# A change to a kernel

A Trainium2 kernel in raw Bass. Each change is traced through the code before it is run; then its result is given, and at the end why.

## The inputs

From the reference program:

~~~python
D_MODEL = 1024
BATCH = 1
SEQ = 256
DEPTH = 1
N_MIXERS = 4
EPS = 1e-6
CONV_WIDTH = 31
HGRN_EXPAND = 128
HGRN_HEADS = D_MODEL // HGRN_EXPAND
HGRN_CHUNK = 64
POOL_WINDOWS = (2, 4, 8, 16)
POOL_GROUPS = len(POOL_WINDOWS)
POOL_DIM = D_MODEL // POOL_GROUPS
SB_HEADS = 16
SB_HEAD_DIM = D_MODEL // SB_HEADS
SB_BLOCK = 128
MOE_GROUPS = 4
MOE_EXPERTS_PER_GROUP = 8
MOE_EXPERTS = MOE_GROUPS * MOE_EXPERTS_PER_GROUP
MOE_TOP_K = 2
MOE_HIDDEN = D_MODEL // 2
MOE_BLOCK = 128
DEPTH_2 = 2
N_A = DEPTH_2 // 2
N_B = DEPTH_2 - N_A
H_A = 16
NOPE_A = 64
ROPE_A = 32
V_A = 64
Q_LORA = 768
KV_LORA = 256
WIDTH_A = H_A * V_A
QBLOCK = 128
H_B = 16
HD_B = 64
WIDTH_B = H_B * HD_B
MOBA_BLOCK = 256
MOBA_TOPK = 3
QCHUNK = 8
THETA = 10000.0
LN_EPS = 1e-5
RMS_EPS = 1e-6
ALPHA = (2 * DEPTH_2) ** 0.25
BETA = (8 * DEPTH_2) ** (-0.25)
_drawn_inputs = setup_inputs
def setup_inputs(seed=0):
    out = dict(first_inputs(seed))
    for name, value in second_inputs(seed + 1).items():
        if name != "x":
            out[name + "_2"] = value
    return out
def setup_inputs(seed=0):
    import zlib
    import numpy as np
    out = dict(_drawn_inputs(seed))
    spreads = {}
    factors = {'ada_b': 3.007,
     'norm_mix_g': 5.403,
     'conv_b_in': 8.0,
     'conv_b_dw': 7.356,
     'conv_ln_g': 4.909,
     'conv_ln_b': 6.692,
     'moe_b_rg': 8.0,
     'moe_b_re': 8.0,
     'mla_q_norm_2': 8.0,
     'mla_kv_norm_2': 8.0}
    for name, (base, spread) in spreads.items():
        noise = np.random.default_rng([zlib.crc32(name.encode()), seed]).standard_normal(out[name].shape)
        drawn = base * np.exp(spread * noise) if base else spread * noise
        out[name] = __import__('jax').numpy.asarray(drawn.astype(out[name].dtype))
    for name, factor in factors.items():
        out[name] = (out[name] * factor).astype(out[name].dtype)
    return out
~~~

## The kernel

This version passes the check below. Parts that the changes do not touch are left out, as marked.

~~~python
from contextlib import ExitStack
import numpy as np
import concourse.bass as bass
from concourse import mybir
ALU = mybir.AluOpType
ACT = mybir.ActivationFunctionType
F32 = mybir.dt.float32
I32 = mybir.dt.int32
AX = mybir.AxisListType
P = 128
T = 256
NT = T // P
D = 1024
KD = D // P
TAPS = 31
EXPERTS = 32
GROUPS = 4
PER_GROUP = EXPERTS // GROUPS
CHOICES = GROUPS + EXPERTS
HIDDEN = 512
KF = HIDDEN // P
SLOTS_A = 2 * T
WIN = 64
PADDED = SLOTS_A + WIN
NOWHERE = SLOTS_A
BIG = 1e30
EPS = 1e-6
LN_EPS = 1e-5
ALPHA = 4 ** 0.25
HEADS = 16
NOPE, ROPE = 64, 32
QK = NOPE + ROPE
HD = 64
KQ = 768 // P
KKV = 256 // P
SCALE_A = QK ** -0.5
SCALE_B = HD ** -0.5
SLOT = 4096
RING = 9
RING_C = 7
BODY = 3
LOOPS = EXPERTS // BODY
PEELED = EXPERTS - LOOPS * BODY
PE_TAPS = 7
DIAGS = 8
SPLIT = 640
ROWS_AT = 13
GATES_AT = 13
C_IDENT, C_ONES = 0, P
R_STRICT, R_IOTA = 0, P
R_IOTA32 = R_IOTA
R_IOTA2 = P + SLOTS_A
R_COLS = 2 * P + SLOTS_A
A_MASK, A_COS, A_SIN = 0, T, 2 * T
A_COLS = 3 * T
B_COLS = 2 * T
# ... lines 57 to 59 left out
COL = {}
# ... lines 61 to 67 left out
PAR = _at + TAPS * KD
DW_ROWS = TAPS * KD // 2
def two_blocks(nc, A, out):
    with ExitStack() as ctx:
        def sb(name, shape, dt=F32):
            return ctx.enter_context(nc.sbuf_tensor(name, shape, dt))
        sems = {}
        def sem(name):
            if name not in sems:
                sems[name] = ctx.enter_context(nc.semaphore(name))
            return sems[name]
        R0 = RING * SLOT
        R = R0 + KD * T
        arena = sb("arena", [P, R + 13312])
        consts = sb("consts", [P, 2 * P])
        par = sb("par", [P, PAR])
# ... lines 84 to 87 left out
        ps = [ctx.enter_context(nc.psum_tensor(f"bank{i}", [P, 512], F32)) for i in range(8)]
        def area(off, k, n):
            return arena[:, off:off + k * n].rearrange("p (k n) -> p k n", k=k)
        ident = consts[:, C_IDENT:C_IDENT + P]
        ones = consts[:, C_ONES:C_ONES + P]
        def col(name, j=0):
            return par[:, COL[name] + j:COL[name] + j + 1]
# ... lines 95 to 102 left out
        y = area(R + 8432, KD, T)
        sg = area(R + 10480, 4, T)
        diag = area(R + 11504, DIAGS, P)
        rows = area(R + 12528, 4, P)
        cact = area(R + 13040, KD, 32)
        ada_rows = arena[:, R + 12528:R + 13040]
        std = arena[:, R + 6144:R + 6144 + T]
        scaled = x_tok.rearrange("p a b -> p (a b)").rearrange("p (k n) -> p k n", k=KD)
        h2 = area(R + 4608, KD, T)
        h2_tok = area(R + 6656, NT, D)
        small = arena[:, R + 9216:R + 10240]
        sel = area(R + 10240, NT, SLOTS_A)
        rc = arena[:, R + 12528:R + 12528 + R_COLS]
        wr = arena[:, R + 8704:R + 8704 + KD * CHOICES].rearrange("p (k n) -> p k n", k=KD)
        logit_rows = small[0:CHOICES, 640:640 + T]
        xg = area(R, KD, PADDED)
        xw = [area(R + 4608 + b * KD * WIN, KD, WIN) for b in range(BODY)]
        weighted = [area(R + 6144 + b * NT * P, NT, P) for b in range(BODY)]
        silu_g = arena[0:WIN, R + 6912:R + 6912 + HIDDEN]
        hid = arena[0:WIN, R + 7424:R + 7424 + HIDDEN]
        turned_e = [arena[:, R + 10240 + b * 512:R + 10752 + b * 512] for b in range(BODY)]
        hid_t = [a[:, 0:KF * WIN].rearrange("p (f n) -> p f n", f=KF) for a in turned_e]
        comb = [a[:, KF * WIN:512] for a in turned_e]
        y_e = arena[:, R + 11776:R + 12288]
        qh = area(RING_C * SLOT, HEADS, T)
        kh = area((RING_C + 1) * SLOT, HEADS, T)
        cq = area(R, KQ + KKV, T)
        gate = area(R + 2048, KD, T)
        v = area(R + 4096, NT, D)
        o = area(R + 6144, KD, T)
        sq2 = o
        raw = area(R + 6144, 4, 2 * T)
        prob = area(R + 8192, 4, 3 * P)
        prob_t = area(R + 9728, 4, 3 * P)
        ac = arena[:, R + 11264:R + 11264 + A_COLS]
        std2 = arena[:, R + 12032:R + 12288]
        smin = area(R + 12288, 4, 2)
        ssum = area(R + 12296, 4, 2)
# ... lines 141 to 149 left out
        def slot(s, k=KD, n=512):
            return arena[:, s * SLOT:s * SLOT + k * n].rearrange("p (k n) -> p k n", k=k)
        use, fills, reads = {}, [0] * 8, [0] * 8
        def plan(name, b, readers=1, counted=1):
            use[name] = (b, fills[b], reads[b], reads[b] + readers)
            fills[b] += counted
            reads[b] += readers
# ... lines 157 to 164 left out
            plan(("glu_g", j), 2 * (j % 2) + 1)
        for pair in range(KD // 2):
            plan(("conv", pair), 4 + pair % 2, readers=2, counted=0)
        for g in (1, 2):
            plan(("ada", g), 5 + g)
            plan(("mod", g), g - 1)
        plan("mean1", 6, readers=0)
        plan("var1", 7)
        for j in range(KD):
            plan(("proj1", j), j % 4)
        plan("ms2", 7)
        plan("logit_rows", 4)
        plan("logit", 5)
        for t in range(NT):
            for half in range(2):
                plan(("h2tok", t, half), 2 * t + half)
        plan("rank", 4, 1)
        for j in range(KD):
            plan(("gather", j), j % 4)
        BEFORE_EXPERTS = list(reads)
        for n in range(4):
            plan(("acc", n), 4 + n, readers=2, counted=0)
        plan("ms3", 7)
        for j in range(KQ + KKV):
            plan(("cq", j), j % 4)
        plan("msq", 7)
        plan("mskv", 6)
        plan("krope", 4)
        for j in range(KD // 2):
            plan(("gate", 0, j), j % 4)
        for t in range(NT):
            for n in range(2):
                plan(("v1", t, n), 2 * t + n)
        for g in range(HEADS // 4):
            plan(("kn", g), g % 4, readers=2)
        for g in range(HEADS // 4):
            plan(("qn", g), g % 2, readers=2)
            plan(("qr", g), 2 + g % 2)
        for layer in (0, 1):
# ... lines 204 to 211 left out
            for i in range(HEADS + 3):
                if i < HEADS:
                    plan(("s", layer, i), i % 2)
                if 0 <= i - 2 < HEADS:
                    plan(("pt", layer, i - 2), 2 + i % 2)
                if 0 <= i - 3 and (i - 3) % 2 == 0:
                    plan(("o", layer, (i - 3) // 2), 4 + (i - 3) // 2 % 2)
            for t in range(NT):
# ... lines 220 to 229 left out
        def may_fill(pe, name):
            b, _, before, _ = use[name]
            if before:
                pe.wait_ge(sem(f"bank{b}_read"), before)
            return ps[b]
        def filled(eng, name):
            b, n, _, _ = use[name]
            eng.wait_ge(sem(f"bank{b}_full"), n + 1)
            return ps[b]
        def full(name):
            return sem(f"bank{use[name][0]}_full")
        def read(name):
            return sem(f"bank{use[name][0]}_read")
        def moved(eng, name):
            b, _, _, after = use[name]
            eng.wait_ge(sem(f"bank{b}_read"), after)
        def partly_moved(eng, name, n):
            b, _, before, _ = use[name]
            eng.wait_ge(sem(f"bank{b}_read"), before + n)
        def cols(w, lo, n, k=KD):
            return w[:, lo:lo + n].rearrange("(k p) n -> p k n", p=P)
        chunks = []
        def chunk(name, s, parts, last):
            chunks.append((name, s, parts, last))
# ... lines 254 to 257 left out
        for i, (kind, n) in enumerate(order):
# ... lines 259 to 261 left out
            elif kind == "glu":
                w = arena[:, s * SLOT:(s + 1) * SLOT].rearrange("p (k n) -> p k n", k=KD)
                chunk((kind, n), s, [(w[:, :, 0:256], cols(win, 256 * n, 256)),
                                     (w[:, :, 256:512], cols(win, D + 256 * n, 256))], ("glu_g", 2 * n + 1))
            else:
                chunk((kind, n), s, [(slot(s), cols(A["conv_w_out"][0], 512 * n, 512))], ("proj1", 4 * n + 3))
        CHUNKS_A = len(chunks)
        assert CHUNKS_A % RING == 0
        def next_c():
            return (RING_C - 1 + len(chunks) - CHUNKS_A) % RING_C
# ... lines 272 to 299 left out
        for i, (name, s, parts, _) in enumerate(chunks):
            if i == CHUNKS_A:
                EXPERT_BASE = list(count)
# ... lines 303 to 307 left out
        def arrived(eng, name):
            eng.wait_ge(sem(f"slot{place[name]}"), landed[name])
            return place[name]
        gu_full, silu_done, hid_ready = sem("gate_up_full"), sem("silu_done"), sem("hidden_ready")
        t_full, t_moved = sem("turned_full"), sem("turned_moved")
        y_full, y_moved, win_ready = sem("down_full"), sem("down_moved"), sem("window_ready")
        GU_BANK, Y_BANK, T_BANK = ps[0], ps[1], ps[2]
        ACC = ps[4:8]
        C_T = BODY
        expert_w = [A["moe_w_gate"][0], A["moe_w_up"][0], A["moe_w_down"][0]]
        def overflow(eng):
            eng.wait_ge(sem("table_ready"), 1)
            most = eng.value_load(table[0:1, EXPERTS:EXPERTS + 1], min_val=0, max_val=T)
            return most > WIN
        S_P1, S_P2, S_W1, S_W2 = 1000, 1002, 1004, 1006
        block = ctx.enter_context(nc.Block())
# ... lines 324 to 326 left out
            def load(i):
                _, s, parts, _ = chunks[i]
                for dst, src in parts:
                    sp.dma_start(dst, src).then_inc(sem(f"slot{s}"), 16)
# ... lines 331 to 336 left out
            def load_matrix(e, b, m):
                s = 3 * b + m
                dst = slot(s) if m < 2 else slot(s, KF, D)
                src = expert_w[m][bass.ds(e, 1)].rearrange("e (k p) n -> p (e k) n", p=P)
                sp.dma_start(dst, src).then_inc(sem(f"slot{s}"), 16)
# ... lines 342 to 391 left out
        def _(pool):
# ... lines 393 to 400 left out
                                       ALU.mult, ALU.add).then_inc(sem("diag_ready"), 1)
                    made += 1
            pool.wait_ge(sem("diag_used"), made)
            pool.memset(y_e, 0.0).then_inc(sem("zeros_ready"), 1)
            pool.wait_ge(sem("h2_ready"), KD)
            pool.memset(xg[:, :, SLOTS_A:PADDED], 0.0).then_inc(sem("pad_ready"), 1)
            pool.wait_ge(sem("pad_ready"), 1)
            pool.wait_ge(sem("table_ready"), 1)
            def window(e, r, b, ready):
                place = e if r == 0 else e + (4 + EXPERTS * r)
                ranks = small[:, P * r:P * (r + 1)].rearrange("p (q e) -> p q e", q=2 * NT)
                pool.tensor_copy(own[:, b, :].unsqueeze(2), ranks[:, :, bass.ds(e, 1)]).then_inc(sem("own_ready"), 1)
                pool.wait_ge(sem("own_ready"), e + 1 if r == 0 else e * 3 + (EXPERTS + r))
                at = pool.value_load(table[0:1, bass.ds(place, 1)], min_val=0, max_val=SLOTS_A)
                for t in range(NT):
                    pool.tensor_scalar(weighted[b][:, t, :], rc[:, R_IOTA2:R_IOTA2 + P], own[:, b, t:t + 1],
                                             own[:, b, NT + t:NT + t + 1], ALU.is_equal, ALU.mult)
                if b == 0 and r == 0:
                    for j in range(KD - 4, KD):
                        moved(pool, ("gather", j))
                pool.tensor_copy(xw[b], xg[:, :, bass.ds(at, WIN)]).then_inc(ready, 1)
            with pool.Fori(0, LOOPS) as it:
                for b in range(BODY):
                    pool.wait_ge(t_full, it * BODY + (b + 1))
                    window(it * BODY + b, 0, b, win_ready)
            for b in range(PEELED):
                pool.wait_ge(t_full, LOOPS * BODY + b + 1)
                window(LOOPS * BODY + b, 0, b, win_ready)
            pool.sem_inc(sem("over_done"), 1)
            with pool.If(overflow(pool)):
                pool.wait_ge(sem("combined"), 1)
                with pool.Fori(0, EXPERTS) as e:
                    for r in range(1, 4):
                        pool.wait_ge(sem("over_done"), e * 3 + r)
                        window(e, r, 0, sem("over_window"))
            pool.wait_ge(sem("krope_ready"), 1)
            src = raw[NOPE:QK, 3, 0:T].unsqueeze(1).broadcast_to((ROPE, HEADS, T))
# ... lines 438 to 443 left out
            def scale_probs(n):
                pool.wait_ge(sem("sum_inverse"), n + 1)
                b = n % 4
                pool.tensor_scalar(prob[:, b, 0:P], prob[:, b, 0:P], srec[:, b, 0:1], 0.0, ALU.mult, ALU.add)
                pool.tensor_scalar(prob[:, b, P:3 * P], prob[:, b, P:3 * P], srec[:, b, 1:2], 0.0,
                                   ALU.mult, ALU.add).then_inc(sem("probs_ready"), 1)
# ... lines 450 to 480 left out
        def _(act):
            def rows_of(name):
                a = A[name]
                n = len(a.shape)
                flat = a if n == 1 else a.rearrange("a b -> (a b)")
                return flat.rearrange("(r n) -> r n", n=P)
# ... lines 487 to 498 left out
            def norm_std(name, n, eps):
                bank = filled(act, name)
                to = std if name in ("ms1", "var1", "ms2") else std2
                act.activation(to, bank[:, 0:T], ACT.Sqrt, bias=eps, scale=1.0 / n).then_inc(read(name), 1)
# ... lines 503 to 515 left out
            def sigmoid(j):
                bank = filled(act, ("glu_g", j))
                if j >= 4:
                    moved(act, ("glu_a", j - 4))
                act.activation(sg[:, j % 4, :], bank[:, 0:T], ACT.Sigmoid, bias=col("conv_b_in", KD + j)) \
                    .then_inc(read(("glu_g", j)), 1)
            def convolved(pair):
                act.wait_ge(sem("conv_done"), 2 * pair + 2)
                bank = ps[use[("conv", pair)][0]]
                for c in range(2):
                    j = 2 * pair + c
                    act.activation(y[:, j, :], bank[:, c * T:(c + 1) * T], ACT.Identity, bias=col("conv_b_dw", j)) \
                        .then_inc(read(("conv", pair)), 1)
# ... lines 529 to 552 left out
                    act.dma_start(wr[:, :, GROUPS:CHOICES], cols(A["moe_w_re"][0], 0, EXPERTS)) \
                        .then_inc(sem("router_in"), 16)
            norm_std("ms2", D, eps6)
            for j in range(KD):
                act.wait_ge(sem("h2_scaled"), j + 1)
                act.activation(h2[:, j, :], scaled[:, j, :], ACT.Identity, bias=mod[:, 24 + j:25 + j]) \
                    .then_inc(sem("h2_ready"), 1)
            for t in range(NT):
                for half in range(2):
                    name = ("h2tok", t, half)
                    bank = filled(act, name)
                    act.activation(h2_tok[:, t, half * 512:(half + 1) * 512], bank[:, :], ACT.Copy) \
                        .then_inc(read(name), 1)
            act.wait_ge(sem("group_shifted"), 1)
            act.activation(small[:, 80:88], small[:, 80:88], ACT.Exp).then_inc(sem("group_exp"), 1)
            act.wait_ge(sem("pair_shifted"), 1)
            act.activation(small[:, 88:90], small[:, 88:90], ACT.Exp).then_inc(sem("pair_exp"), 1)
            for j in range(0, KD, 2):
                bank = filled(act, ("gather", j))
                act.activation(xg[:, j, 0:SLOTS_A], bank[:, :], ACT.Copy).then_inc(read(("gather", j)), 1)
            def silu(full_sem, n, done):
                act.wait_ge(full_sem, n)
                act.activation(silu_g, GU_BANK[WIN:2 * WIN, :], ACT.Silu).then_inc(done, 1)
            def move_turned(full_sem, n, b, done):
                act.wait_ge(full_sem, n)
                act.activation(turned_e[b], T_BANK[:, :], ACT.Copy).then_inc(done, 1)
            silu(gu_full, 1, silu_done)
            with act.Fori(0, LOOPS) as it:
                for b in range(BODY):
                    move_turned(t_full, it * BODY + (C_T + b + 1), b, t_moved)
                    silu(gu_full, it * BODY + (b + 2), silu_done)
            for e in range(LOOPS * BODY + 1, EXPERTS + 1):
                move_turned(t_full, C_T + e, (e - 1) % BODY, t_moved)
                if e < EXPERTS:
                    silu(gu_full, e + 1, silu_done)
            more = overflow(act)
            act.wait_ge(sem("combined"), 1)
            with act.If(more):
                with act.Fori(0, 3 * EXPERTS) as n:
                    silu(sem("over_gate_up"), n + 1, sem("over_silu"))
                    move_turned(sem("over_turned"), n + 1, 0, sem("over_turned_moved"))
                act.wait_ge(sem("over_done"), 3 * EXPERTS + 1)
            for j in range(KD):
                moved(act, ("acc", j // 2))
                act.activation(sq2[:, j, :], xT[:, j, :], ACT.Square).then_inc(sem("squared3"), 1)
# ... lines 598 to 606 left out
            bank = filled(act, "krope")
            act.activation(raw[NOPE:QK, 3, 0:T], bank[NOPE:QK, 0:T], ACT.Copy).then_inc(read("krope"), 1)
            for j in range(KD // 2):
                name = ("gate", 0, j)
                bank = filled(act, name)
                act.activation(gate[:, j, :], bank[:, 0:T], ACT.Silu).then_inc(read(name), 1)
            for t in range(NT):
                name = ("v1", t, 0)
                bank = filled(act, name)
                act.activation(v[:, t, 0:512], bank[:, :], ACT.Copy).then_inc(read(name), 1)
            for g in range(HEADS // 4):
                name = ("kn", g)
                bank = filled(act, name)
                act.activation(kh[0:NOPE, 4 * g:4 * g + 4:2, :], bank[0:NOPE, :].rearrange("p (h n) -> p h n", h=2),
                               ACT.Copy).then_inc(read(name), 1)
            for g in range(HEADS // 4):
                name = ("qn", g)
                bank = filled(act, name)
                act.activation(qh[0:NOPE, 4 * g:4 * g + 4:2, :], bank[0:NOPE, :].rearrange("p (h n) -> p h n", h=2),
                               ACT.Copy).then_inc(read(name), 1)
                name = ("qr", g)
                bank = filled(act, name)
                if g >= 2:
                    act.wait_ge(sem("q_ready"), g - 1)
                act.activation(raw[:, g % 2, 0:T], bank[:, 0:T], ACT.Copy).then_inc(read(name), 1)
            def attention(layer):
                for i in range(HEADS + 2):
# ... lines 634 to 646 left out
                    if i >= 2:
# ... lines 648 to 650 left out
                        if n >= 4:
                            filled(act, ("o", layer, (n - 4) // 2))
                        act.activation(prob_t[:, n % 4, :], bank[:, 0:3 * P], ACT.Copy).then_inc(read(name), 1)
            def out_norm(layer):
                for t in range(NT):
                    act.wait_ge(sem("moments_ready"), NT * layer + t + 1)
                    act.activation(stats[:, t, 14:15], stats[:, t, 13:14], ACT.Sqrt, bias=eps5) \
                        .then_inc(sem("row_deviation"), 1)
            def turned_back(t):
                name = ("back", t, 0)
                bank = filled(act, name)
                for j in range(KD // 2):
                    act.activation(xT[:, j, t * P:(t + 1) * P], bank[:, j * P:(j + 1) * P], ACT.Identity,
                                   bias=col("ln_b_2", j), scale=col("ln_g_2", j)).then_inc(read(name), 1)
# ... lines 665 to 669 left out
            for n in range(2):
                for j in range(KD):
                    name = ("raw", n, j)
                    bank = filled(act, name)
                    if n:
                        act.wait_ge(sem("turned"), j + 1)
                    act.activation(raw_b[:, j, :], bank[:, 0:T], ACT.Copy).then_inc(read(name), 1)
                for w in range(4):
                    name = ("gate", 1, w) if n else ("v2", w // 2, w % 2)
# ... lines 679 to 681 left out
                    else:
                        act.activation(v[:, w // 2, (w % 2) * 512:(w % 2 + 1) * 512], bank[:, :], ACT.Copy) \
                            .then_inc(read(name), 1)
            attention(1)
            out_norm(1)
        @block.tensor
        def _(pe):
# ... lines 689 to 702 left out
            def total(name, src, tiles, ready):
                bank = may_fill(pe, name)
                for k in range(tiles):
                    ready(k)
                    mm = pe.matmul(bank[:, 0:T], ones, src[:, k, :], start=(k == 0), stop=(k == tiles - 1))
                mm.then_inc(full(name), 1)
            def project(name, w, lo, m, rhs, k0=0, n=T, at=0, part=0, tiles=KD, done=True, ready=None):
                bank = ps[use[name][0]]
                for k in range(tiles):
                    if ready:
                        ready(k)
                    mm = pe.matmul(bank[part:part + m, at:at + n], w[:, k, lo:lo + m], rhs[:, k0 + k, :],
                                   start=(k == 0), stop=(k == tiles - 1))
                if done:
                    mm.then_inc(full(name), 1)
            total("ms1", sq, KD, lambda k: pe.wait_ge(sem("squared0"), k + 1))
            def ada(g):
                pe.wait_ge(sem("c_ready"), 1)
                bank = may_fill(pe, ("ada", g))
                for i in range(4):
                    w = slot(arrived(pe, ("ada", 4 * g + i)))
                    for k in range(KD):
                        for c in range(4):
                            mm = pe.matmul(bank[32 * c:32 * c + 32, i * P:(i + 1) * P], cact[:, k, :],
                                           w[:, k, c * P:(c + 1) * P], start=(k == 0), stop=(k == KD - 1),
                                           skip_group_check=True)
                mm.then_inc(full(("ada", g)), 1)
            def ada_columns(g):
                bank = may_fill(pe, ("mod", g))
                moved(pe, ("ada", g))
                for i in range(4):
                    mm = pe.transpose(bank[:, i * P:(i + 1) * P], ada_rows[:, i * P:(i + 1) * P], ident)
                mm.then_inc(full(("mod", g)), 1)
            ada(0)
            ada_columns(0)
            def glu(j):
                w = slot(arrived(pe, ("glu", j // 2)))
                may_fill(pe, ("glu_a", j))
                project(("glu_a", j), w, (j % 2) * P, P, h,
                        ready=(lambda k: pe.wait_ge(sem("h_ready"), k + 1)) if j == 0 else None)
                may_fill(pe, ("glu_g", j))
                project(("glu_g", j), w, 256 + (j % 2) * P, P, h)
            def convolve(j):
                bank = may_fill(pe, ("conv", j // 2))
                pe.wait_ge(sem("u_edge"), 1)
                moved(pe, ("glu_a", j))
                for w in range(PE_TAPS):
                    made = j * PE_TAPS + w
                    pe.wait_ge(sem("diag_ready"), made + 1)
                    mm = pe.matmul(bank[:, (j % 2) * T:(j % 2 + 1) * T], diag[:, made % DIAGS, :],
                                   u[:, j, w:w + T], start=(w == 0), stop=(w == PE_TAPS - 1))
                    mm.then_inc(sem("diag_used"), 1)
# ... lines 755 to 781 left out
            def token_major(t, half):
                name = ("h2tok", t, half)
                bank = may_fill(pe, name)
                for j in range(4):
                    mm = pe.transpose(bank[:, j * P:(j + 1) * P], h2[:, 4 * half + j, t * P:(t + 1) * P], ident)
                mm.then_inc(full(name), 1)
# ... lines 788 to 797 left out
            def open_sums(n):
                pe.wait_ge(sem(f"bank{4 + n}_read"), BEFORE_EXPERTS[4 + n])
                pe.matmul(ACC[n][:, :], ones[0:1, :], y_e[0:1, :], start=True, stop=False, skip_group_check=True)
            pe.wait_ge(sem("zeros_ready"), 1)
            for n in (2, 3, 1):
                open_sums(n)
            pe.wait_ge(sem("chosen"), 1)
            pe.wait_ge(sem("route_in"), 16)
            bank = may_fill(pe, "rank")
            strict = rc[:, R_STRICT:R_STRICT + P]
            picked = small[:, 384:448].rearrange("p (t e) -> p t e", t=NT)
            pe.matmul(bank[:, 0:32], strict, picked[:, 0, :], start=True, stop=True)
            pe.matmul(bank[:, 32:64], ones, picked[:, 0, :], start=True, stop=False)
            pe.matmul(bank[:, 32:64], strict, picked[:, 1, :], start=False, stop=True)
            pe.matmul(bank[:, 64:96], ones, picked[:, 0, :], start=True, stop=False)
            pe.matmul(bank[:, 64:96], ones, picked[:, 1, :], start=False, stop=True).then_inc(full("rank"), 1)
            open_sums(0)
            for j in range(KD):
                name = ("gather", j)
                bank = may_fill(pe, name)
                for t in range(NT):
                    pe.wait_ge(sem("sel_ready"), t + 1)
                    moved(pe, ("h2tok", t, j // 4))
                    mm = pe.matmul(bank[:, :], h2_tok[:, t, j * P:(j + 1) * P], sel[:, t, :],
                                   start=(t == 0), stop=(t == NT - 1))
                mm.then_inc(full(name), 1)
            for b in range(4):
                if BEFORE_EXPERTS[b]:
                    pe.wait_ge(sem(f"bank{b}_read"), BEFORE_EXPERTS[b])
            def gate_up(b, wu, wg):
                for k in range(KD):
                    for half, w in ((0, wu), (1, wg)):
                        mm = pe.matmul(GU_BANK[half * WIN:(half + 1) * WIN, :], xw[b][:, k, :], w[:, k, :],
                                       start=(k == 0), stop=(k == KD - 1), skip_group_check=True)
                return mm
            def turn(b):
                for t in range(NT):
                    lo = KF * WIN + t * P
                    pe.transpose(T_BANK[:, lo:lo + P], weighted[b][:, t, :], ident)
                for f in range(KF):
                    mm = pe.transpose(T_BANK[:, f * WIN:(f + 1) * WIN], hid[:, f * P:(f + 1) * P],
                                      ident[0:WIN, 0:WIN])
                return mm
            def down(b, w):
                for f in range(KF):
                    for half in range(2):
                        mm = pe.matmul(Y_BANK[half * WIN:(half + 1) * WIN, :], hid_t[b][:, f, :],
                                       w[:, f, half * 512:(half + 1) * 512], start=(f == 0), stop=(f == KF - 1),
                                       skip_group_check=True)
                return mm
            def combine(b):
                for j in range(4):
                    for half in range(2):
                        rows_ = slice(half * WIN, (half + 1) * WIN)
                        mm = pe.matmul(ACC[2 * half + j // 2][:, (j % 2) * T:(j % 2 + 1) * T],
                                       y_e[rows_, j * P:(j + 1) * P], comb[b][rows_, :],
                                       start=False, stop=False, skip_group_check=True)
                return mm
            def begin(e, b, uses, first=False):
                pe.wait_ge(win_ready, e + 1)
                pe.wait_ge(sem(f"slot{3 * b}"), uses(3 * b, 0))
                pe.wait_ge(sem(f"slot{3 * b + 1}"), uses(3 * b + 1, 0))
                if not first:
                    pe.wait_ge(hid_ready, e)
                gate_up(b, slot(3 * b + 1), slot(3 * b)).then_inc(gu_full, 1)
            def finish(e, b, uses, second=False):
                b1, b2 = (b - 1) % BODY, (b - 2) % BODY
                pe.wait_ge(hid_ready, e)
                turn(b1).then_inc(t_full, 1)
                if not second:
                    pe.wait_ge(y_moved, e - 1)
                    combine(b2)
                pe.wait_ge(sem(f"slot{3 * b1 + 2}"), uses(3 * b1 + 2, -1 if b == 0 else 0))
                pe.wait_ge(t_moved, e)
                down(b1, slot(3 * b1 + 2, KF, D)).then_inc(y_full, 1)
            def last_uses(s, back):
                return (LOOPS + 1 + back) * 16 + EXPERT_BASE[s]
            for e in range(BODY):
                begin(e, e, lambda s, back: EXPERT_BASE[s] + 16, first=e == 0)
                if e:
                    finish(e, e, lambda s, back: EXPERT_BASE[s] + 16, second=e == 1)
            with pe.Fori(1, LOOPS) as it:
                for b in range(BODY):
                    for part in (begin, finish):
                        part(it * BODY + b, b, lambda s, back: it * 16 + (EXPERT_BASE[s] + 16 + 16 * back))
            for b in range(PEELED):
                e = LOOPS * BODY + b
                finish(e, b, last_uses)
                begin(e, b, last_uses)
            more = overflow(pe)
            finish(EXPERTS, EXPERTS % BODY, last_uses)
            pe.wait_ge(y_moved, EXPERTS)
            combine((EXPERTS - 1) % BODY).then_inc(sem("combined"), 1)
            with pe.If(more):
                with pe.Fori(0, EXPERTS) as e:
                    pe.wait_ge(sem("over_in"), e * 48 + 48)
                    for r in range(3):
# ... lines 895 to 934 left out
            def pairs(name, w, heads, lo, rhs, k0, tiles):
                bank = may_fill(pe, name)
                for c in range(2):
                    for k in range(tiles):
                        for half in range(2):
                            mm = pe.matmul(bank[half * NOPE:(half + 1) * NOPE, c * T:(c + 1) * T],
                                           w[:, k, heads + 2 * c + half, lo:lo + NOPE], rhs[:, k0 + k, :],
                                           start=(k == 0), stop=(k == tiles - 1), skip_group_check=True)
                mm.then_inc(full(name), 1)
# ... lines 944 to 955 left out
            def more_gates(layer, w, i):
                tile = i // 3
                name = ("gates", layer, tile // 2)
                bank = may_fill(pe, name) if i % 6 == 0 else ps[use[name][0]]
                for k in range(3 * (i % 3), min(3 * (i % 3) + 3, KD)):
                    mm = pe.matmul(bank[:, (tile % 2) * T:(tile % 2 + 1) * T], w[:, k, tile * P:(tile + 1) * P],
                                   xT[:, k, :], start=(k == 0), stop=(k == KD - 1), skip_group_check=True)
                if i % 6 == 5:
                    mm.then_inc(full(name), 1)
            def attention(layer, q_of, k_of, ready, w):
                for i in range(HEADS + 3):
# ... lines 967 to 984 left out
                    if i >= 3:
# ... lines 986 to 994 left out
                        if n % 2:
                            mm.then_inc(full(name), 1)
                    if layer == 0 and 0 <= i - ROWS_AT < 2 * NT:
                        t, half = divmod(i - ROWS_AT, 2)
                        name = ("rows", t, half)
# ... lines 1000 to 1003 left out
            def out_layer(layer):
                ws = [slot(arrived(pe, ("wo", layer, half))) for half in range(2)]
                for t in range(NT):
                    for half in range(2):
# ... lines 1008 to 1014 left out
                        mm.then_inc(full(name), 1)
                        if layer == 0 and t == 1:
                            turn_back(half)
            def turn_back(t):
                pe.wait_ge(sem("row_normed"), t + 1)
                for half in range(2):
                    name = ("back", t, half)
                    bank = may_fill(pe, name)
                    for j in range(4):
                        mm = pe.transpose(bank[:, j * P:(j + 1) * P],
                                          x_rows[:, t, (4 * half + j) * P:(4 * half + j + 1) * P], ident)
                    mm.then_inc(full(name), 1)
            def ready_a(i):
                if i == 0:
                    pe.wait_ge(sem("krope_spread"), 1)
                    for g in range(HEADS // 4):
                        moved(pe, ("kn", g))
                    pe.wait_ge(sem("mla_in"), 16)
                    for t in range(NT):
                        for n in range(2):
                            moved(pe, ("v1", t, n))
                moved(pe, ("qn", i // 4))
                pe.wait_ge(sem("q_ready"), i // 4 + 1)
# ... lines 1038 to 1040 left out
            def layer_ready(k):
                for t in range(NT):
                    partly_moved(pe, ("back", t, k // 4), k % 4 + 1)
# ... lines 1044 to 1065 left out
            def ready_b(i):
                if i == 0:
                    for t in range(NT):
                        for n in range(2):
                            moved(pe, ("v2", t, n))
                pe.wait_ge(sem("turned"), KD + i // 2 + 1)
# ... lines 1072 to 1076 left out
        def _(dve):
            steps = [0]
            def then(ins):
                steps[0] += 1
                ins.then_inc(sem("vector_step"), 1)
                dve.wait_ge(sem("vector_step"), steps[0])
            rstd_count = [0]
            def inverse(name, parked):
                moved(dve, name)
                dve.reciprocal(parked, std if name in ("ms1", "var1", "ms2") else std2) \
                    .then_inc(sem("rstd_ready"), 1)
                rstd_count[0] += 1
                dve.wait_ge(sem("rstd_ready"), rstd_count[0])
                return parked
            def rstd_of(name):
                return inverse(name, ps[use[name][0]][:, T:2 * T])
# ... lines 1093 to 1102 left out
            def ada_row(g):
                bank = filled(dve, ("ada", g))
                dve.tensor_copy(ada_rows, bank[:, :]).then_inc(read(("ada", g)), 1)
            def modulation(g):
                bank = filled(dve, ("mod", g))
                dve.tensor_tensor(mod[:, 16 * g:16 * g + 16].rearrange("p (i c) -> p i c", i=4),
                                  bank[:, :].rearrange("p (i c n) -> p i c n", i=4, c=4)[:, :, :, 0],
                                  par[:, 16 * g:16 * g + 16].rearrange("p (i c) -> p i c", i=4),
                                  ALU.add).then_inc(read(("mod", g)), 1)
                moved(dve, ("mod", g))
# ... lines 1113 to 1121 left out
            def merge_glu(j):
                bank = filled(dve, ("glu_a", j))
                moved(dve, ("glu_g", j))
                dve.scalar_tensor_tensor(out=u[:, j, TAPS - 1:], in0=bank[:, 0:T], scalar=col("conv_b_in", j),
                                         in1=sg[:, j % 4, :], op0=ALU.add, op1=ALU.mult) \
                    .then_inc(read(("glu_a", j)), 1)
# ... lines 1128 to 1182 left out
            def tmp(at, n, e):
                return small[:, at:at + n * e].rearrange("p (t e) -> p t e", t=n)
            def wide(a, n):
                return a.unsqueeze(2).broadcast_to((P, NT, n))
# ... lines 1187 to 1253 left out
            dve.wait_ge(sem("slots_known"), 1)
            iota = rc[:, R_IOTA:R_IOTA + SLOTS_A]
            for t in range(NT):
                then(dve.tensor_scalar(sel[:, t, :], iota, small[:, S_P1 + t:S_P1 + t + 1], None, ALU.is_equal))
                dve.scalar_tensor_tensor(out=sel[:, t, :], in0=iota, scalar=small[:, S_P2 + t:S_P2 + t + 1],
                                         in1=sel[:, t, :], op0=ALU.is_equal, op1=ALU.add) \
                    .then_inc(sem("sel_ready"), 1)
            for t in range(NT):
# ... lines 1262 to 1265 left out
            then(dve.scalar_tensor_tensor(out=pos.rearrange("p t e -> p (t e)"),
                                          in0=pos.rearrange("p t e -> p (t e)"), scalar=1.0,
                                          in1=picked.rearrange("p t e -> p (t e)"), op0=ALU.add, op1=ALU.mult))
            for r in range(4):
                if r < 3:
                    then(dve.tensor_copy(small[:, P * r + 64:P * r + 128], small[:, 448:512]))
                then(dve.tensor_scalar(small[:, P * r:P * r + 64], pos.rearrange("p t e -> p (t e)"),
                                       -1.0 - WIN * r, None, ALU.add))
            row = tmp(740, 1, 132)[0:1, 0, :]
            then(dve.tensor_copy(row[:, 0:EXPERTS], start[0:1, :]))
            then(dve.memset(row[:, EXPERTS:EXPERTS + 4], 0.0))
            then(dve.tensor_reduce(row[:, EXPERTS:EXPERTS + 1], cnt[0:1, :], AX.X, ALU.max))
            for r in range(1, 4):
                lo = EXPERTS + 4 + EXPERTS * (r - 1)
                then(dve.tensor_scalar(row[:, lo:lo + EXPERTS], start[0:1, :], float(WIN * r), float(NOWHERE),
                                       ALU.add, ALU.min))
            dve.tensor_copy(table[0:1, :], row).then_inc(sem("table_ready"), 1)
            for j in range(1, KD, 2):
                bank = filled(dve, ("gather", j))
                dve.tensor_copy(xg[:, j, 0:SLOTS_A], bank[:, :]).then_inc(read(("gather", j)), 1)
            def gated(done):
                dve.tensor_tensor(hid, GU_BANK[0:WIN, :], silu_g, ALU.mult).then_inc(done, 1)
            def move_result(done):
                dve.tensor_copy(y_e, Y_BANK[:, :]).then_inc(done, 1)
            dve.wait_ge(silu_done, 1)
            gated(hid_ready)
            with dve.Fori(1, EXPERTS) as e:
                dve.wait_ge(silu_done, e + 1)
                dve.wait_ge(t_full, e + C_T)
                gated(hid_ready)
                dve.wait_ge(y_full, e)
                move_result(y_moved)
            more = overflow(dve)
            dve.wait_ge(y_full, EXPERTS)
            move_result(y_moved)
            dve.wait_ge(sem("combined"), 1)
            with dve.If(more):
                with dve.Fori(0, 3 * EXPERTS) as n:
                    dve.wait_ge(sem("over_silu"), n + 1)
                    gated(sem("over_hidden"))
                    dve.wait_ge(sem("over_down"), n + 1)
                    move_result(sem("over_down_moved"))
                dve.wait_ge(sem("over_done"), 3 * EXPERTS + 1)
            for j in range(KD):
# ... lines 1310 to 1367 left out
            def attention(layer, scale):
                for i in range(HEADS + 4):
# ... lines 1370 to 1382 left out
                    if 1 <= i <= HEADS:
                        b = (i - 1) % 4
                        dve.wait_ge(sem("exp_done"), 2 * (HEADS * layer + i))
                        dve.reciprocal(srec[:, b, :], ssum[:, b, :]).then_inc(sem("sum_inverse"), 1)
                    if i >= 5 and (i - 5) % 2 == 0 and (i - 5) // 2 < HEADS // 2:
                        merge(layer, (i - 5) // 2)
                    if layer == 0 and 0 <= i - ROWS_AT - 1 < 2 * NT:
                        t, half = divmod(i - ROWS_AT - 1, 2)
                        bank = filled(dve, ("rows", t, half))
                        dve.tensor_copy(x_rows[:, t, half * 512:(half + 1) * 512], bank[:, :]) \
                            .then_inc(read(("rows", t, half)), 1)
            def merge(layer, p):
                name = ("o", layer, p)
                bank = filled(dve, name)
                moved(dve, ("gate", layer, p) if p < 4 else ("gates", layer, (p - 4) // 2))
                dve.tensor_tensor(o[:, p, :], bank[:, 0:T], gate[:, p, :], ALU.mult).then_inc(read(name), 1)
# ... lines 1399 to 1458 left out
_USED = ["x", "c", "ada_w", "ada_b", "norm_mix_g", "norm_ffn_g", "final_g", "conv_w_in", "conv_b_in",
# ... lines 1460 to 1463 left out
def shape_constants():
    base = np.concatenate([np.eye(P), np.ones((P, P))], 1)
    i = np.arange(P)
    route = np.concatenate([i[:, None] < i[None, :],
                            np.broadcast_to(np.arange(SLOTS_A), (P, SLOTS_A)),
                            np.broadcast_to(np.arange(P) % WIN, (P, P))], 1)
    mask = np.concatenate([np.zeros((P, P)), np.where(i[None, :] <= i[:, None], 0.0, -BIG)], 1)
    def tables(dim):
        inv = np.float32(10000.0) ** (-np.arange(0, dim, 2, dtype=np.float32) / np.float32(dim))
        ang = np.arange(T, dtype=np.float32)[None, :] * inv.astype(np.float32)[:, None]
        ang = np.concatenate([ang, ang], 0)
        return np.cos(ang), np.sin(ang)
# ... lines 1476 to 1479 left out
    mla[:, A_COS:A_COS + T] = np.tile(cos, (P // ROPE, 1))
    mla[:, A_SIN:A_SIN + T] = np.tile(sin * sign, (P // ROPE, 1))
    cos, sin = tables(HD)
    away = np.where(np.arange(HD) < HD // 2, 1.0, -1.0)[:, None]
    moba = np.concatenate([np.tile(cos, (2, 1)), np.tile(sin * away, (2, 1))], 1)
    return {"k_base": base, "k_route": route, "k_mla": mla, "k_moba": moba}
def kernel(**inputs):
# ... lines 1487 to 1493 left out
    for name, a in given.items():
        arrays[f"in_{name}"] = a
        A[name] = nc.dram_tensor(f"in_{name}", a.shape, mybir.dt.from_np(a.dtype), kind="ExternalInput").ap()
    out = nc.dram_tensor("out_0", (1, T, D), F32, kind="ExternalOutput").ap()
# ... lines 1498 to 1501 left out
~~~

## The check

Each version is built for the chip and then run in the instruction-level simulator with its race detector on. The run must end, and the outputs must be finite and agree with the reference within bounds. A version can fail by a data race, a semaphore race, a deadlock, NaN or inf, wrong values, a read of memory that it has not written, or a refusal by the build. The simulator fills memory that was never written with NaN and refuses most reads of bytes that still belong to an earlier tile.

## Change 1, to the kernel above

~~~diff
--- before.py
+++ after.py
@@ -179,8 +179,9 @@
             for half in range(2):
                 plan(("h2tok", t, half), 2 * t + half)
         plan("rank", 4, 1)
-        for j in range(KD):
-            plan(("gather", j), j % 4)
+        for half in range(2):
+            for j in range(KD):
+                plan(("gather", half, j), 1 + (j - 4) % 3 if half and j >= 4 else j % 4)
         BEFORE_EXPERTS = list(reads)
         for n in range(4):
             plan(("acc", n), 4 + n, readers=2, counted=0)
@@ -415,9 +416,9 @@
                 for t in range(NT):
                     pool.tensor_scalar(weighted[b][:, t, :], rc[:, R_IOTA2:R_IOTA2 + P], own[:, b, t:t + 1],
                                              own[:, b, NT + t:NT + t + 1], ALU.is_equal, ALU.mult)
-                if b == 0 and r == 0:
-                    for j in range(KD - 4, KD):
-                        moved(pool, ("gather", j))
+                if b < 2 and r == 0:
+                    for j in range(KD):
+                        moved(pool, ("gather", b, j))
                 pool.tensor_copy(xw[b], xg[:, :, bass.ds(at, WIN)]).then_inc(ready, 1)
             with pool.Fori(0, LOOPS) as it:
                 for b in range(BODY):
@@ -567,9 +568,14 @@
             act.activation(small[:, 80:88], small[:, 80:88], ACT.Exp).then_inc(sem("group_exp"), 1)
             act.wait_ge(sem("pair_shifted"), 1)
             act.activation(small[:, 88:90], small[:, 88:90], ACT.Exp).then_inc(sem("pair_exp"), 1)
+            def gathered(half, j):
+                name = ("gather", half, j)
+                bank = filled(act, name)
+                act.activation(xg[:, j, half * T:(half + 1) * T], bank[:, 0:T], ACT.Copy).then_inc(read(name), 1)
             for j in range(0, KD, 2):
-                bank = filled(act, ("gather", j))
-                act.activation(xg[:, j, 0:SLOTS_A], bank[:, :], ACT.Copy).then_inc(read(("gather", j)), 1)
+                gathered(0, j)
+            gathered(1, 0)
+            gathered(1, 2)
             def silu(full_sem, n, done):
                 act.wait_ge(full_sem, n)
                 act.activation(silu_g, GU_BANK[WIN:2 * WIN, :], ACT.Silu).then_inc(done, 1)
@@ -577,6 +583,8 @@
                 act.wait_ge(full_sem, n)
                 act.activation(turned_e[b], T_BANK[:, :], ACT.Copy).then_inc(done, 1)
             silu(gu_full, 1, silu_done)
+            gathered(1, 4)
+            gathered(1, 6)
             with act.Fori(0, LOOPS) as it:
                 for b in range(BODY):
                     move_turned(t_full, it * BODY + (C_T + b + 1), b, t_moved)
@@ -812,18 +820,20 @@
             pe.matmul(bank[:, 64:96], ones, picked[:, 0, :], start=True, stop=False)
             pe.matmul(bank[:, 64:96], ones, picked[:, 1, :], start=False, stop=True).then_inc(full("rank"), 1)
             open_sums(0)
-            for j in range(KD):
-                name = ("gather", j)
+            def gather(half, j):
+                name = ("gather", half, j)
                 bank = may_fill(pe, name)
                 for t in range(NT):
                     pe.wait_ge(sem("sel_ready"), t + 1)
                     moved(pe, ("h2tok", t, j // 4))
-                    mm = pe.matmul(bank[:, :], h2_tok[:, t, j * P:(j + 1) * P], sel[:, t, :],
+                    mm = pe.matmul(bank[:, 0:T], h2_tok[:, t, j * P:(j + 1) * P], sel[:, t, half * T:(half + 1) * T],
                                    start=(t == 0), stop=(t == NT - 1))
                 mm.then_inc(full(name), 1)
-            for b in range(4):
-                if BEFORE_EXPERTS[b]:
-                    pe.wait_ge(sem(f"bank{b}_read"), BEFORE_EXPERTS[b])
+            for j in range(KD):
+                gather(0, j)
+            for j in range(4):
+                gather(1, j)
+            pe.wait_ge(sem("bank0_read"), BEFORE_EXPERTS[0])
             def gate_up(b, wu, wg):
                 for k in range(KD):
                     for half, w in ((0, wu), (1, wg)):
@@ -874,6 +884,11 @@
                 return (LOOPS + 1 + back) * 16 + EXPERT_BASE[s]
             for e in range(BODY):
                 begin(e, e, lambda s, back: EXPERT_BASE[s] + 16, first=e == 0)
+                if e == 0:
+                    for j in range(4, KD):
+                        gather(1, j)
+                    for b in range(1, 4):
+                        pe.wait_ge(sem(f"bank{b}_read"), BEFORE_EXPERTS[b])
                 if e:
                     finish(e, e, lambda s, back: EXPERT_BASE[s] + 16, second=e == 1)
             with pe.Fori(1, LOOPS) as it:
@@ -1280,15 +1295,22 @@
                 then(dve.tensor_scalar(row[:, lo:lo + EXPERTS], start[0:1, :], float(WIN * r), float(NOWHERE),
                                        ALU.add, ALU.min))
             dve.tensor_copy(table[0:1, :], row).then_inc(sem("table_ready"), 1)
+            def gathered(half, j):
+                name = ("gather", half, j)
+                bank = filled(dve, name)
+                dve.tensor_copy(xg[:, j, half * T:(half + 1) * T], bank[:, 0:T]).then_inc(read(name), 1)
             for j in range(1, KD, 2):
-                bank = filled(dve, ("gather", j))
-                dve.tensor_copy(xg[:, j, 0:SLOTS_A], bank[:, :]).then_inc(read(("gather", j)), 1)
+                gathered(0, j)
+            gathered(1, 1)
+            gathered(1, 3)
             def gated(done):
                 dve.tensor_tensor(hid, GU_BANK[0:WIN, :], silu_g, ALU.mult).then_inc(done, 1)
             def move_result(done):
                 dve.tensor_copy(y_e, Y_BANK[:, :]).then_inc(done, 1)
             dve.wait_ge(silu_done, 1)
             gated(hid_ready)
+            gathered(1, 5)
+            gathered(1, 7)
             with dve.Fori(1, EXPERTS) as e:
                 dve.wait_ge(silu_done, e + 1)
                 dve.wait_ge(t_full, e + C_T)
~~~

### Trace

1. Hunks in order.
   - Plan: `("gather", j)` becomes `("gather", half, j)`, banks 0-3. The last four of half 1 go to banks 1, 2, 3, 1.
   - Pool: windows 0 and 1 wait for the reads of half `b`.
   - ACT: even j copies to `xg[:, j, half*T:(half+1)*T]`. (1,0) and (1,2) come before the first `silu`; (1,4) and (1,6) come after it.
   - PE: `gather(half, j)` has a 256-wide output. Eight of half 0 and four of half 1 run, then a wait on `bank0_read`.
   - PE: after `begin(0)`, gathers (1,4..7) run, then waits on the bank 1-3 reads.
   - DVE: odd j likewise, with (1,5) and (1,7) after the first `gated`.

2. Do plan order and issue order agree per bank?
   - Bank 0: (0,0), (0,4), (1,0).
   - Bank 1: (0,1), (0,5), (1,1), (1,4), (1,7).
   - Bank 2: (0,2), (0,6), (1,2), (1,5).
   - Bank 3: (0,3), (0,7), (1,3), (1,6).
   
   PE issues them in exactly this order. `may_fill` waits for `before` reads, so each fill follows the preceding drain. Bank 1's read semaphore is raised by DVE three times, then ACT, then DVE. Between the ACT and DVE increments stands `gather(1,7)`, which waits for ACT's read and then raises `bank1_full`. The count cannot be met by a different increment, so the bank protocol is sound.

3. Are the shapes legal? `bank[:, 0:T]` is 256 fp32, half of a 2 KiB bank. `sel[:, t, half*T:(half+1)*T]` has 256 columns. Destination `xg` columns 0:256 and 256:512 together give `SLOTS_A` = 512, and `gathered` covers all eight j in each half. Shapes and coverage are in order.

4. Could GU_BANK, `ps[0]`, be overwritten while a gather result still sits there? The last gather in bank 0 is (1,0), and `pe.wait_ge(sem("bank0_read"), BEFORE_EXPERTS[0])` precedes `begin(0)`. Late gathers stay in banks 1-3. T_BANK and Y_BANK (2 and 1) are first used in `finish(1)`, after the three waits on banks 1-3. No bank conflict follows.

5. Does window 0 need half 1?
   - Expert 0's `start` should be slot 0, which gives columns 0:64. The lines computing `start` are left out.
   - Expert 1 may start as late as 256, but window 1 waits for every half-1 read before copying.
   - Later windows follow window 1 on the Pool program, whose waits have already passed.
   
   On loop trips 1 and later the constant thresholds are already met. In a middle trip, it=5, b=0 is expert 15, and it waits on half 0 again at once. The peeled windows 30 and 31 repeat the waits, also met.

6. Can the new order deadlock?
   - Before `begin(0)`, PE needs reads of half 0 and (1,0). ACT and DVE perform these before their first wait on expert work.
   - `win_ready` 1 needs `table_ready`, which DVE raises before gathering, and the half-0 drains.
   - After gate_up 0, ACT passes `gu_full >= 1` and DVE passes `silu_done >= 1`. Then the late copies run.
   - (1,4) needs DVE's read of (1,1), and (1,7) needs ACT's read of (1,4). Both readers get there.
   - Window 1 waits for `t_full >= 2`. The initial `C_T` = 3 increments are in left-out lines; the base needs them too, since `begin(1)` precedes the first `finish`.
   
   The printed waits form no cycle.

7. The gathers' inputs now live longer, so their addresses matter. Offsets from R, in fp32 columns:
   - `h2_tok = area(R + 6656, NT, D)`: 6656..8704, with t=0 at 6656..7680 and t=1 at 7680..8704.
   - `sel`: 10240..11264.
   - `xw`: 4608..6144.
   - `weighted`: 6144..6912.
   - `silu_g`: 6912..7424 on partitions 0..63.
   - `hid`: 7424..7936 on partitions 0..63.
   - `turned_e`: 10240..11776.
   
   Late gathers read `h2_tok[:, t, j*P:(j+1)*P]` for j=4..7. At t=0 those are j=4: 7168..7296, j=5: 7296..7424, j=6: 7424..7552, j=7: 7552..7680.

8. Is `silu_g` written while gather (1,4) or (1,5) still needs its columns? `silu(gu_full, 1, silu_done)` waits only for `gu_full >= 1`, then writes 6912..7424. That covers all of j=4 and j=5 at t=0 on partitions 0..63. The increment of `gu_full` comes from the last matmul of `gate_up` in `begin(0)`. The `gather(1, 4)` matmuls stand after it on PE, and no later PE event is among ACT's waits. ACT's `filled(act, ("gather", 1, 4))` comes after the silu, too late to protect it. PE for its part waits only for `sel_ready`, the `h2tok` reads and bank 1's reads, none of which concerns silu. The read and the write therefore have no order in either direction.

9. Does the base close that overlap? There all eight gathers precede `begin(0)`, and the loop `for b in range(4)` waits for their drains before `gate_up`. Thus `gu_full` 1 implied that all `h2_tok` reads were done. The diff keeps only bank 0's wait in that place, and the bank 1-3 waits now stand after the late gathers.

10. `hid` repeats the pattern. `dve.wait_ge(silu_done, 1)` then `gated(hid_ready)` writes 7424..7936, overlapping j=6 and j=7 at t=0. `gather(1,6)` waits for bank 3's read of (1,3), which DVE made before `gated`. `gather(1,7)` waits for ACT's read of (1,4), which follows silu but not DVE's `gated`. DVE waits for neither gather before writing. Here again nothing orders write against read.

11. Remaining overlaps.
    - `weighted[2]` (6656..6912) touches h2_tok j=0,1 at t=0. Those gathers are drained before window 2, because window 1 waits on all half-1 reads.
    - `turned_e[0]` overlaps `sel`, but `move_turned` needs `t_full >= 4`, produced in `finish(1)` after the bank 1-3 waits.
    - `xw[0]` overlies `h2`. Its transposes finished before the h2tok drains that the gathers wait on.
    - t=1 of j=4..7 is at 8192..8704, outside `silu_g` and `hid`.

12. Weighing: the bank counts, windows and progress hold up, but the scratch reuse does not. The first fault met would be ACT's `silu_g` write against PE's read of `h2_tok[:, 0, 512:768]` in gathers (1,4) and (1,5). DVE's `hid` write against gathers (1,6) and (1,7) comes next. Both lack ordering whatever the timing; corrupted gathered rows may also result, but the detector should report the access pair first. The forecast is a data race in SBUF.

Verdict before the run: it fails with a data race (chance of passing: 4 in 100).

### Result

The version failed with a data race.

~~~text
RaceCondition: Single-core race (core 0)
WRITE(arena) without proper synchronization with prior op READ(arena) which is PE instruction #774, but this WRITE is only synchronized with PE instructions through #773.
Prior Instruction I-2511 :  PE Matmult wait:S[bank1_read]>=10 out=[dt.float32@bank1_set:[[512, 128], [1, 256]]] in=[dt.float32@arena_set+49408:[[52224, 128], [1, 256]], dt.float32@arena_set+46080:[[52224, 128], [1, 128]]] start_tensor_calc=True stop_tensor_calc=False tile_size=(128, 128) tile_position=(0, 0) 
Current Instruction I-1031 : ACT Activation wait:S[gate_up_full]>=1 out=[dt.float32@arena_set+45824:[[52224, 64], [1, 512]]] in=[dt.float32@bank0_set+32768:[[512, 64], [1, 512]], 0, 1, 0] func=ActivationFunctionType.Silu  update:S[silu_done]++1
~~~

## Trying a fix

Steps 8 and 10 found it. ACT I-1031 writes `silu_g` with only `gate_up_full` >= 1, while PE I-2511, waiting on `bank1_read` >= 10, reads `h2_tok` at arena byte 46080, tile j=4. Putting each drain before its engine's scratch write, `hid`'s included, supplies the missing order.

~~~diff
--- before.py
+++ after.py
@@ -583,7 +583,7 @@
                 act.wait_ge(full_sem, n)
                 act.activation(turned_e[b], T_BANK[:, :], ACT.Copy).then_inc(done, 1)
-            silu(gu_full, 1, silu_done)
             gathered(1, 4)
             gathered(1, 6)
+            silu(gu_full, 1, silu_done)
             with act.Fori(0, LOOPS) as it:
                 for b in range(BODY):
@@ -1308,8 +1308,8 @@
             def move_result(done):
                 dve.tensor_copy(y_e, Y_BANK[:, :]).then_inc(done, 1)
+            gathered(1, 5)
+            gathered(1, 7)
             dve.wait_ge(silu_done, 1)
             gated(hid_ready)
-            gathered(1, 5)
-            gathered(1, 7)
             with dve.Fori(1, EXPERTS) as e:
                 dve.wait_ge(silu_done, e + 1)
~~~

ACT now passes the full count of (1,6) before writing `silu_g`, and DVE that of (1,7) before writing `hid`, so PE's reads of tiles 4 to 7 are finished. No late gather waits for silu or `gated`, and `begin(1)` follows them, so no cycle arises and counts stay. The remaining risk is a fault that the first one hid, such as window 0's dynamic read of `xg` beside half 1's writes; it weighs little. Chance of passing: 87 in 100.

The patched version passed the check.

The pass confirms that both reordered drains give the order that was missing; the patched version was not run on a chip, and the DVE hunk had no run alone. The patch cures the fault. It orders the first `silu` after gathers (1,4) to (1,6) and the first `gated` after all four late gathers. For `silu` that is one gather more than the overlap asks: by the code, `filled(act, ("gather", 1, 5))` before it would do, but that form was not run. One correction: "arena byte 46080" is an fp32 element offset, R + 7168 with R = 38912, as the row step 52224 shows.

## Why change 1 failed

An engine's write into scratch needs a wait that covers every earlier read of those columns by another engine; a semaphore raised before the read cannot supply it. Before the change all gathers and the waits on their banks stood ahead of `begin(0)`, so `gate_up_full` covered the reads. The Trainium skill's page "Trainium Architecture — The Big Picture" says that the engines run in parallel and synchronize only through semaphores, so a chip is exposed to corrupted gathered rows as well, depending on timing.

The trace in hindsight. Step 8 decided it, with step 7's addresses, and step 9 names the protection that was lost. Step 8's list of PE's waits is incomplete for gather (1,5), which waits for bank 2's reads; the last of them is ACT's drain of (1,2), made before `silu`, so the conclusion stands. Step 10's second overlap follows from the code, though no message names it, and the patched version orders it as well. Its pass also fits steps 2 to 6, since it keeps the bank plan and the order of the gathers on PE. Step 5 on expert 0's `start` and step 6 on the first three `t_full` increments rested partly on left-out lines, as both said.

To carry over. When reads are moved past the instruction whose semaphore releases another engine, recompute the address ranges of that engine's next writes against the moved reads' operands, not only the PSUM banks. A wait that used to cover those reads may no longer do so.
